# A change to a kernel

A Trainium2 kernel in raw Bass. Each change is traced through the code before it is run; then its result is given, and at the end why.

## The inputs

From the reference program:

~~~python
D_MODEL = 1024
BATCH = 1
SEQ = 256
DEPTH = 1
DEC_BATCH = 8
DEC_SEQ = 4
PAST_LEN = 2048
PAGE_SIZE = 128
D_RNN = D_MODEL
N_GATE_BLOCKS = 8
GATE_BLOCK = D_RNN // N_GATE_BLOCKS
CONV_A_WIDTH = 4
RG_C = 8.0
D_CONF = D_MODEL
CONF_WIDTH = 31
N_EXPERTS = 32
TOP_K = 4
D_EXPERT = D_MODEL
SWIGLU_LIMIT = 7.0
SWIGLU_ALPHA = 1.702
EPS = 1e-6
D_IN = D_RNN + 2 * D_CONF + 2 * D_MODEL
kernel_name = 'hawk_conformer_moe_parallel_step'
_drawn_inputs = setup_inputs
def setup_inputs(seed: int = 0) -> dict:
    key = jax.random.key(seed)
    ks = jax.random.split(key, 40)
    f32 = jnp.float32
    nrm = lambda k, shape, s: jax.random.normal(k, shape, f32) * s
    L = DEPTH
    lam_u = jax.random.uniform(ks[10], (L, D_RNN), f32, minval=0.9, maxval=0.999)
    lam_s = lam_u ** (1.0 / RG_C)
    return {
        'x_prompt': nrm(ks[0], (BATCH, SEQ, D_MODEL), 1.0),
        'x_sample': nrm(ks[1], (DEC_BATCH, DEC_SEQ, D_MODEL), 1.0),
        'state_conv_a': nrm(ks[2], (L, DEC_BATCH, CONV_A_WIDTH - 1, D_RNN), 1.0),
        'state_h': nrm(ks[3], (L, DEC_BATCH, D_RNN), 0.5),
        'state_conf': nrm(ks[4], (L, DEC_BATCH, CONF_WIDTH - 1, D_CONF), 0.5),
        'g_mix': 1.0 + nrm(ks[5], (L, D_MODEL), 0.02),
        'w_in': nrm(ks[6], (L, D_MODEL, D_IN), D_MODEL ** -0.5),
        'w_conv_a': nrm(ks[7], (L, CONV_A_WIDTH, D_RNN), CONV_A_WIDTH ** -0.5),
        'b_conv_a': nrm(ks[8], (L, D_RNN), 0.02),
        'w_rg_a': nrm(ks[9], (L, N_GATE_BLOCKS, GATE_BLOCK, GATE_BLOCK), GATE_BLOCK ** -0.5),
        'b_rg_a': nrm(ks[11], (L, D_RNN), 0.02),
        'w_rg_x': nrm(ks[12], (L, N_GATE_BLOCKS, GATE_BLOCK, GATE_BLOCK), GATE_BLOCK ** -0.5),
        'b_rg_x': nrm(ks[13], (L, D_RNN), 0.02),
        'rg_lambda': jnp.log(lam_s) - jnp.log1p(-lam_s),
        'w_conf_dw': nrm(ks[14], (L, CONF_WIDTH, D_CONF), CONF_WIDTH ** -0.5),
        'b_conf_dw': nrm(ks[15], (L, D_CONF), 0.02),
        'g_conf_ln': 1.0 + nrm(ks[16], (L, D_CONF), 0.02),
        'b_conf_ln': nrm(ks[17], (L, D_CONF), 0.02),
        'w_conf_pw': nrm(ks[18], (L, D_CONF, D_MODEL), D_CONF ** -0.5),
        'b_conf_pw': nrm(ks[19], (L, D_MODEL), 0.02),
        'w_out': nrm(ks[20], (L, D_MODEL, D_MODEL), D_MODEL ** -0.5),
        'g_ffn': 1.0 + nrm(ks[21], (L, D_MODEL), 0.02),
        'w_router': nrm(ks[22], (L, D_MODEL, N_EXPERTS), D_MODEL ** -0.5),
        'b_router': nrm(ks[23], (L, N_EXPERTS), 0.01),
        'w_gate': nrm(ks[24], (L, N_EXPERTS, D_MODEL, D_EXPERT), D_MODEL ** -0.5),
        'b_gate': nrm(ks[25], (L, N_EXPERTS, D_EXPERT), 0.02),
        'w_up': nrm(ks[26], (L, N_EXPERTS, D_MODEL, D_EXPERT), D_MODEL ** -0.5),
        'b_up': nrm(ks[27], (L, N_EXPERTS, D_EXPERT), 0.02),
        'w_down': nrm(ks[28], (L, N_EXPERTS, D_EXPERT, D_MODEL), D_EXPERT ** -0.5),
        'b_down': nrm(ks[29], (L, N_EXPERTS, D_MODEL), 0.02),
        'g_final': 1.0 + nrm(ks[30], (D_MODEL,), 0.02),
    }
def setup_inputs(seed=0):
    import zlib
    import numpy as np
    out = dict(_drawn_inputs(seed))
    spreads = {}
    factors = {'b_rg_a': 12.833,
     'b_conf_ln': 3.131,
     'b_router': 3.109,
     'b_gate': 6.605,
     'b_up': 8.0,
     'b_down': 6.285,
     'g_final': 21.28,
     'b_rg_x': 5.056}
    for name, (base, spread) in spreads.items():
        noise = np.random.default_rng([zlib.crc32(name.encode()), seed]).standard_normal(out[name].shape)
        drawn = base * np.exp(spread * noise) if base else spread * noise
        out[name] = __import__('jax').numpy.asarray(drawn.astype(out[name].dtype))
    for name, factor in factors.items():
        out[name] = (out[name] * factor).astype(out[name].dtype)
    return out
~~~

## The kernel

This version passes the check below. Parts that the changes do not touch are left out, as marked.

~~~python
from contextlib import ExitStack
import numpy as np
import concourse.bass as bass
from concourse import mybir
from concourse.alu_op_type import AluOpType as ALU
ACT = mybir.ActivationFunctionType
F32 = mybir.dt.float32
BF16 = mybir.dt.bfloat16
I32 = mybir.dt.int32
AX_X = mybir.AxisListType.X
P = 128
D = 1024
NT = D // P
T_P = 256
SEQS, STEPS = 8, 4
T_S = SEQS * STEPS
T = T_P + T_S
TILES = 3
T_PAD = TILES * P
KA, KC = 4, 31
HA, HC = KA - 1, KC - 1
E = 32
CAP = 64
EPS = 1e-6
RG_C = 8.0
LIMIT, ALPHA = 7.0, 1.702
W_DW, W_CA, B_CA, B_RA, B_RX, LAM, B_DW, G_LN, B_LN, B_PW = 0, 31, 35, 36, 37, 38, 39, 40, 41, 42
N_PAR = 43
SLOTS = 6
KQ = NT // 2
# ... lines 31 to 36 stand in the diff
OUT_BANKS = (BK_OUT, BK_GU, BK_SEL)
def mixer_jobs():
    jobs = [(f"hn{k}", "v") for k in range(NT)]
    for c in range(NT):
        jobs += [(f"va{c}", "a"), (f"vb{c}", "a")]
        if c == 0:
            jobs += [("par", "v")]
        if c == 1:
            jobs += [("sta", "a")] + [(f"stc{i}", "a") for i in range(4)]
    jobs += [(f"xa{c}", "a") for c in range(NT)]
    jobs += [(f"ga{c}", "a") for c in range(4)]
    jobs += [(f"ga{c}", "a") for c in range(4, NT)]
    jobs += [("gb0", "a"), ("gb1", "a"), ("mean", "v")]
    jobs += [(f"gb{c}", "a") for c in (2, 3, 4)]
    jobs += [("var", "v")]
    for c in range(NT):
        if c == 3:
            jobs += [("gb5", "a")] + [(f"st{h}", "a") for h in range(2)]
        jobs += [(f"r{c}", "a"), (f"i{c}", "a")]
    jobs += [("gb6", "a"), ("gb7", "a")]
    jobs += [(f"pw{c}", "v") for c in range(NT)]
    jobs += [(f"ho{h}", "a") for h in range(2)]
    jobs += [(n, "v") for n in ("out2", "out00", "ht2a", "ht2b", "out01", "logits2", "ht0a", "ht0b", "out10", "logits0",
                                "ht1a", "out11", "ht1b", "logits1", "rank")]
    return jobs
JOBS = mixer_jobs()
JOB = {name: j for j, (name, _) in enumerate(JOBS)}
def emptied_before(j, who):
    return sum(w == who for _, w in JOBS[:j + 1])
def build(nc, A, O):
    with ExitStack() as ctx:
        def sb(name, shape, dt=F32):
            return ctx.enter_context(nc.sbuf_tensor(name, shape, dt))
        def sem(name):
            return ctx.enter_context(nc.semaphore(name))
# ... lines 72 to 81 left out
        slot_no = sb("slot_no", [P, CAP])
        bias_rows = sb("bias_rows", [P, E], BF16)
# ... lines 84 to 96 left out
        rank = sb("rank", [P, TILES, E])
        rnk2 = sb("rnk2", [P, TILES, E])
        counts = sb("counts", [P, E + 1], I32)
        cntf = sb("cntf", [P, E + 1])
        WS = 21504
        ws = sb("ws", [P, WS])
# ... lines 103 to 155 left out
        x_e = take(2 * NT * CAP).rearrange("p (k b s) -> p k b s", b=2, k=NT)
        hid_t_w = take(2 * NT * CAP)
# ... lines 158 to 167 left out
        sel = take(2 * TILES * CAP // 2).bitcast(BF16).rearrange("p (i b s) -> p i b s", b=2, i=TILES)
        sel_w_w = take(TILES * 2 * CAP)
# ... lines 170 to 173 left out
        pick = take(2 * 2 * CAP // 2).bitcast(BF16).rearrange("p (b m s) -> p b m s", b=2, m=2)
        early_down = [w_rg_w[:, 0:D], w_rg_w[:, D:2 * D], ws[:, SLOT + D:SLOT + 2 * D], st_rows[:, :]]
        early_down += [spare[:, k * D:(k + 1) * D] for k in range(4)]
        ps = ctx.enter_context(nc.psum_tensor("ps", [P, 8, 512], F32))
# ... lines 178 to 180 left out
        inv_ps = ps[:, BANKS, 0:T]
# ... lines 182 to 186 left out
        s_gain = sem("g_mix_loaded")
# ... lines 188 to 200 left out
        empt_v = sem("psum_emptied_by_vector")
# ... lines 202 to 220 left out
        s_vsum = sem("tiles_summed")
        s_vsq = sem("squares_summed_over_tiles")
        s_lam = sem("decay_exponent_ready")
        s_lexp = sem("decay_exponential_ready")
        s_sp = sem("decay_scales_ready")
        s_aw = sem("decay_and_tanh_ready")
        s_w = sem("tanh_used")
        s_rtt = sem("root_of_tanh_ready")
        s_hs = sem("states_ready")
        s_ln = sem("layer_norm_ready")
        s_sil = sem("silu_gate_ready")
        s_s = sem("silu_ready")
        s_m = sem("merged_ready")
        s_rep = sem("sample_rows_repeated")
        s_hn = sem("h_factor_ready")
        s_split = sem("h_parts_cast")
        s_rest = sem("h_rest_ready")
        s_low = sem("h_low_parts_ready")
        s_selp = sem("first_pair_selections_ready")
        s_raw = sem("raw_parts_cast")
        s_rawr = sem("raw_rests_ready")
        s_rawl = sem("raw_low_parts_ready")
        s_invb = sem("factor_parts_spread")
        s_fac = sem("slot_factors_ready")
        s_gain = sem("slot_gains_ready")
        s_neg = sem("router_shift_ready")
        s_exp = sem("router_exponentials_ready")
        s_mask = sem("mask_ready")
        s_cnt = sem("counts_ready")
        s_sel = sem("selections_ready")
        s_selw = sem("weighted_selections_ready")
        s_pick = sem("gate_up_bias_picks_ready")
        s_pickd = sem("down_bias_picks_ready")
        s_xg = sem("piece_inputs_gathered")
        s_xe = sem("piece_inputs_in_sbuf")
        s_gc = sem("gate_clamped")
        s_uc = sem("up_clamped")
        s_gu0 = sem("first_gate_up_complete")
        s_dearly = sem("early_down_complete")
        s_last = sem("last_rows_landed")
        s_sig = sem("gate_sigmoid_ready")
        s_prod = sem("gate_up_product_ready")
        s_hid = sem("hidden_ready")
        s_htp = sem("hidden_turned")
        s_hts = sem("hidden_t_in_sbuf")
        s_stp = sem("selection_turned")
        s_sts = sem("selection_t_in_sbuf")
        s_y = sem("piece_output_in_sbuf")
        s_sc = sem("output_spread_to_tokens")
# ... lines 270 to 288 left out
        def cols(t):
            return slice(t // KQ * 512 + t % KQ, (t // KQ + 1) * 512, KQ)
# ... lines 291 to 296 left out
        def later(e, n):
            return 2 if type(e) is not int or e > n else 0
        def gu_chunk(e, q):
            return 6 * e - 3 + q - later(e, EARLY + 1)
        def d_chunk(e, q):
            return 6 * e + 7 + q - later(e, EARLY) - (4 if type(e) is int and e == E - 1 else 0)
# ... lines 303 to 307 left out
        def landed_by(m0, e=0):
# ... lines 309 to 311 left out
            apart = 16 if type(m0) is int and m0 >= N_CHUNKS and slot_of(m0) in (slot_of(N_CHUNKS - 2), slot_of(N_CHUNKS - 1)) else 0
# ... lines 313 to 315 left out
        EV = lambda name: emptied_before(JOB[name], "v")
# ... lines 317 to 319 left out
        def longest(eng):
            eng.wait_ge(s_cnt, 1)
            return eng.value_load(counts[0:1, E:E + 1], min_val=0, max_val=T)
        def more_pieces(eng, most, piece, before=None, after=None):
            with eng.If(most > CAP):
                done = eng.alloc_register("pieces_done")
                eng.reg_mov(done, 0)
                with eng.Fori(1, -(-T // CAP)) as r:
                    if before is not None:
                        before(r)
                    with eng.Fori(0, E) as e:
                        count = eng.value_load(counts[0:1, bass.ds(e, 1)], min_val=0, max_val=T)
                        with eng.If(count > r * CAP):
                            piece(e, eng.snap(done), r)
                            eng.reg_add(done, done, 1)
                if after is not None:
                    after()
        with nc.Block() as block:
            @block.sync
            def _(sp):
                for i in range(2):
                    sp.dma_start(acc[:, i, :], A["x_prompt"][0, i * P:(i + 1) * P, :]).then_inc(s_x[i], 16)
                for n in range(MIX_CHUNKS):
# ... lines 343 to 347 left out
                    if n == 4:
# ... lines 349 to 351 left out
                                     A["w_router"][0].rearrange("(q p k) e -> p q k e", q=2, k=KQ)).then_inc(s_rt, 16)
                        sp.dma_start(b_rt[:], A["b_router"].to_broadcast([P, E])).then_inc(s_rt, 16)
                        sp.dma_start(g_ffn[:].rearrange("p (q k) -> p q k", q=2),
                                     A["g_ffn"][0].rearrange("(q p k) -> p q k", q=2, k=KQ)).then_inc(s_rt, 16)
                    if n >= SLOTS:
                        sp.wait_ge(filled, JOB[LAST_FILL[n - SLOTS]] + 1)
                    for h in range(2):
                        if n < 10:
                            c = w_in_cols(n, h)
                            dst = slot_half(n, h).rearrange("p (k n) -> p k n", k=NT)
                            sp.dma_start(dst, w_in[:, :, c:c + 256]).then_inc(s_va if n + h == 0 else landed[n % SLOTS], 16)
                        elif n < 12:
                            k = 4 * (n - 10) + 2 * h
                            dst = slot_half(n, h).rearrange("p (k n) -> p k n", k=2)
                            sp.dma_start(dst, w_pw[:, k:k + 2, :]).then_inc(landed[n % SLOTS], 16)
                        else:
                            dst = slot_half(n, h).rearrange("p (k n) -> p k n", k=4)
                            cols = slice((n - 12) * 512, (n - 11) * 512)
                            sp.dma_start(dst, w_out[:, 4 * h:4 * h + 4, cols]).then_inc(landed[n % SLOTS], 16)
                def load(e, m, slot, kind, q):
                    if type(m) is int and m < SLOTS:
# ... lines 373 to 378 stand in the diff
                    m = q - 1 if e == 0 else gu_chunk(e, q)
                    load(e, m, slot_of(m), "gu", q)
                load_gu(0, 1)
                def load_early(k):
                    sp.dma_start(early_down[k], w_down[EARLY, k // KQ, :, k % KQ * D:(k % KQ + 1) * D]).then_inc(s_early, 16)
                sp.wait_ge(empt_a, EA("st1"))
                sp.dma_start(flat(O[4][0]), st_rows[0:HC, :]).then_inc(s_st, 16)
                for s in range(SEQS):
                    sp.dma_start(O[7][0][s, HC - STEPS:, :], st_rows[R_VS + s * STEPS:R_VS + (s + 1) * STEPS, :]).then_inc(s_st, 16)
                sp.dma_start(flat(O[2][0]), st_rows[R_XP:R_XS, :]).then_inc(s_st, 16)
                sp.dma_start(flat(O[5][0]), st_rows[R_XS:N_NEW, :]).then_inc(s_st, 16)
                sp.wait_ge(filled, JOB["i7"] + 1)
                for k in range(2):
                    load_early(k)
                sp.wait_ge(s_st, N_ST)
                load_early(3)
                load_gu(0, 2)
                sp.wait_ge(filled, JOB["gb7"] + 1)
                sp.wait_ge(s_hs, 1)
                for h in range(2):
                    sp.dma_start(spare[:, h * HALF:(h + 1) * HALF],
# ... lines 400 to 420 left out
                with sp.Fori(EARLY + 2, E) as e:
                    for q in range(4):
                        load(e, gu_chunk(e, q), slot_of(gu_chunk(EARLY + 2, q)), "gu", q)
# ... lines 424 to 433 left out
                def load_piece(e, n, r):
                    for q in range(6):
                        load(e, N_CHUNKS + 6 * n + q, slot_of(N_CHUNKS + q), "gu" if q < 4 else "d", q % 4)
# ... lines 437 to 443 left out
            def _(pool):
# ... lines 445 to 454 left out
                pool.iota(slot_no[:], [[1, CAP]], base=1, channel_multiplier=0,
                          allow_small_or_imprecise_dtypes=True).then_inc(s_const, 1)
                pool.wait_ge(s_const, 5)
                pool.tensor_tensor(cntf[:, 0:E], ident[:, 0:E], ident[:, E:2 * E], ALU.add).then_inc(s_seed, 1)
                pool.wait_ge(s_seed, 3)
                pool.tensor_tensor(bias_rows[:], cntf[:, 0:E], ident[:, 2 * E:3 * E], ALU.add).then_inc(s_const, 1)
# ... lines 461 to 464 left out
                pool.wait_ge(empt_v, EV("hn7"))
# ... lines 466 to 484 left out
                for c in range(0, NT, 2):
# ... lines 486 to 492 left out
                    if c == 0:
                        pool.wait_ge(empt_v, EV("par"))
# ... lines 495 to 498 left out
                    for cc in (c, c + 1):
                        pool.wait_ge(s_v, 2 * cc + 2)
                        v = vx[:, cc, HC + T_P:].rearrange("p (s t) -> p s t", s=SEQS)
                        w = par[:, cc, W_DW:W_DW + KC].unsqueeze(1).to_broadcast([P, SEQS, KC])
# ... lines 503 to 537 left out
                pool.dma_start(g_fin, A["g_final"].rearrange("(a d) -> a d", a=1).to_broadcast([P, D])).then_inc(s_gfin, 16)
                pool.wait_ge(s_store, N_STORES)
            @block.scalar
            def _(act):
                act.dma_start(acc[0:T_S, 2, :], flat(A["x_sample"])).then_inc(s_x[2], 16)
                act.dma_start(g_mix[:], A["g_mix"][0].rearrange("(p k) -> p k", k=NT)).then_inc(s_gain, 16)
# ... lines 544 to 563 left out
                act.copy(inv_all, inv_ps).then_inc(s_inv_sb, 1)
# ... lines 565 to 600 left out
                act.wait_ge(empt_v, EV("mean"))
# ... lines 602 to 604 left out
                act.wait_ge(empt_v, EV("var"))
# ... lines 606 to 654 left out
                for n, i in enumerate((2, 0)):
                    if i == 2:
                        act.wait_ge(s_rep, 1)
                    else:
                        act.wait_ge(empt_v, EV("out01"))
# ... lines 660 to 663 left out
                def half(c):
                    return slice(c * 512, (c + 1) * 512)
# ... lines 666 to 672 left out
                act.wait_ge(empt_v, EV("out10"))
# ... lines 674 to 676 left out
                act.wait_ge(empt_v, EV("out11"))
# ... lines 678 to 699 left out
                def sigmoid(k):
                    act.wait_ge(s_gc, k + 1)
                    if not (type(k) is int and k == 0):
                        act.wait_ge(s_hid, k)
                    act.activation(sig_e, g_e, ACT.Sigmoid, scale=ALPHA).then_inc(s_sig, 1)
                def selection(g):
                    act.wait_ge(s_stp, g + 1)
                    act.copy(sel_t, ps[:, BK_SEL, 0:T_PAD]).then_inc(s_sts, 1)
                def output(k, d, last_chunk, bk=BK_D):
                    if type(k) is int and k == EARLY:
# ... lines 710 to 712 left out
                    for h in range(2):
                        ins = act.copy(y_e[d * CAP:(d + 1) * CAP, h * 512:(h + 1) * 512], ps[h * CAP:(h + 1) * CAP, bk, :])
# ... lines 715 to 720 left out
                def expert(e, b, pair):
# ... lines 722 to 725 left out
                    if type(e) is not int or e < E - 1:
# ... lines 727 to 738 left out
                def last_output(c, halves, done):
                    act.wait_ge(used, d_chunk(E - 1, c) + 1)
                    for h in halves:
                        ins = act.copy(y_e[CAP:2 * CAP, c * 512 + h * 256:c * 512 + (h + 1) * 256],
                                       ps[h * CAP:(h + 1) * CAP, (BK_X, BK_D)[c], 0:256])
# ... lines 744 to 781 left out
            def _(pe):
                def fill(name):
                    j = JOB[name]
                    if j >= BANKS:
                        if emptied_before(j - BANKS, "a"):
                            pe.wait_ge(empt_a, emptied_before(j - BANKS, "a"))
                        if emptied_before(j - BANKS, "v"):
                            pe.wait_ge(empt_v, emptied_before(j - BANKS, "v"))
# ... lines 790 to 804 left out
                for i in range(TILES):
                    n = min(P, T - i * P)
                    ins = nc.tensor.matmul(inv_ps[:, i * P:i * P + n], ones[0:n, :], inv_diag[0:n, i, 0:n], start=True, stop=True)
# ... lines 808 to 812 left out
                def w_in_job(name, n, h, i):
                    w = slot_half(n, h).rearrange("p (k n) -> p k n", k=NT)
                    z = fill(name)
                    for k in range(NT):
                        if name == "va0":
                            pe.wait_ge(empt_v, EV(f"hn{k}"))
# ... lines 819 to 922 left out
                def logits_half(i, h, z):
                    pe.wait_ge(empt_v, EV(f"ht{i}{'ab'[h]}"))
# ... lines 925 to 951 left out
                for h in range(2):
                    turn_h(0, h, (empt_v, EV(f"out0{h}")))
# ... lines 954 to 957 left out
                for k in range(NT):
                    if k == NT // 2:
                        turn_h(1, 0, (empt_v, EV("out10")))
# ... lines 961 to 965 left out
                turn_h(1, 1, (empt_v, EV("out11")))
                keep_warm(fill("rank"), 2)
                logits_half(1, 1, z).then_inc(filled, 1)
                z = fill("rank")
# ... lines 970 to 978 left out
                def slot_factors(z):
# ... lines 980 to 982 left out
                    nc.tensor.matmul(z, ones_h[0:T_S, :], sel[0:T_S, 2].rearrange("p b s -> p (b s)"),
                                     start=False, stop=True).then_inc(s_fac, 1)
                def gather_half(bk, half):
                    for n in range(4):
                        t = 4 * half + n
                        z = ps[:, bk, n * 2 * CAP:(n + 1) * 2 * CAP]
                        for s in range(3):
                            for i in range(2):
                                nc.tensor.matmul(z, h_split[:, s, i, cols(t)], sel[:, i].rearrange("p b s -> p (b s)"),
                                                 start=(s == 0 and i == 0), stop=False)
                        ins = nc.tensor.matmul(z, h_rows[:, cols(t)], sel[:, 2].rearrange("p b s -> p (b s)"),
                                               start=False, stop=True)
                    ins.then_inc(s_xg, 1)
                def gather(k, b):
                    pe.wait_ge(s_sel, k - 1)
                    pe.wait_ge(s_xe, k)
                    for t in range(NT):
                        z = ps[:, BK_X, t * CAP:(t + 1) * CAP]
# ... lines 1001 to 1006 left out
                def gather_pair(e, half):
                    if half == 0:
                        pe.wait_ge(s_sel, e)
                        if type(e) is int and e == 2:
# ... lines 1011 to 1014 left out
                    gather_half(BK_X, half)
                def gate_up_bias(k, b, m, bk=BK_GU):
                    if m == 0:
                        pe.wait_ge(s_pick, k + 1)
                    if not (type(k) is int and k < 2):
                        pe.wait_ge((s_gc, s_uc)[m], k)
                    for h in range(2):
                        nc.tensor.matmul(ps[h * CAP:(h + 1) * CAP, bk + m, :], pick[:, b, 0, :],
                                         bias[:, m, h * 512:(h + 1) * 512], start=True, stop=False)
                def gate_up_rows(b, q, w, last=False, bk=BK_GU):
                    w = w.rearrange("p (k n) -> p k n", k=KQ)
                    for t in range(KQ):
                        for h in range(2):
                            ins = nc.tensor.matmul(ps[h * CAP:(h + 1) * CAP, bk + q // 2, :], x_e[:, KQ * (q % 2) + t, b, :],
                                                   w[:, t, h * 512:(h + 1) * 512], start=False, stop=(last and t == KQ - 1))
                    return ins
                def gate_up_chunk(b, q, slot, fill, bk=BK_GU, last=None):
                    pe.wait_ge(landed[slot], fill)
                    gate_up_rows(b, q, ring[:, slot, :], q % 2 == 1 if last is None else last, bk).then_inc(used, 1)
                def gate_up(k, b, slots, fills, spread=None, early_waits=None, paired=True):
                    gate_up_bias(k, b, 0)
                    pe.wait_ge(s_xe, k + (2 - b if paired else 1))
                    for q in range(4):
                        if q == 2:
                            gate_up_bias(k, b, 1)
                        gate_up_chunk(b, q, slots[q], fills[q])
                        if spread is not None and q < TILES:
# ... lines 1042 to 1044 left out
                def turn_selection(k, g):
                    pe.wait_ge(s_selw, k + 1)
                    if not (type(g) is int and g == 0):
                        pe.wait_ge(s_sts, g)
                    for i in range(TILES):
                        ins = turn(ps[:, BK_SEL, i * P:(i + 1) * P], sel_w[:, i].rearrange("p d s -> p (d s)"))
                    ins.then_inc(s_stp, 1)
                def hidden_ready(k):
                    pe.wait_ge(s_hid, k + 1)
                    if not (type(k) is int and k == 0):
# ... lines 1055 to 1059 left out
                def down_bias(k, b, bk=BK_D):
                    pe.wait_ge(s_hts, k + 1)
                    pe.wait_ge(s_pickd, k + 1)
                    if not (type(k) is int and k == 0):
# ... lines 1064 to 1067 left out
                    for h in range(2):
                        nc.tensor.matmul(ps[h * CAP:(h + 1) * CAP, bk, :], pick[:, b, 1, :],
                                         bias[:, 2, h * 512:(h + 1) * 512], start=True, stop=False)
                def down_rows(b, k0, rows, bk=BK_D):
                    for k, w in enumerate(rows, k0):
                        for h in range(2):
                            ins = nc.tensor.matmul(ps[h * CAP:(h + 1) * CAP, bk, :], hid_t[:, b, k % KQ, k // KQ, :],
# ... lines 1075 to 1079 left out
                def down(k, b, slots, fills, gathered=None):
                    for q in range(2):
                        if gathered is not None:
# ... lines 1083 to 1085 left out
                        down_chunk(b, q, slots[q], fills[q])
                def spread_tile(k, g, i, rows=P, bk=None):
# ... lines 1088 to 1090 left out
                    if bk is None:
                        bk = BK_OUT
                        if not (type(g) is int and g == 0 and i == 0):
# ... lines 1094 to 1096 left out
                            ins = nc.tensor.matmul(ps[:, bk + h, :], sel_t[0:rows, i * P:(i + 1) * P],
                                                   y_e[0:rows, h * 512:(h + 1) * 512], start=True, stop=True)
                    else:
                        for c in range(4):
                            ins = nc.tensor.matmul(ps[c * T_S:(c + 1) * T_S, bk, 0:256], sel_t[:, 2 * P:T],
                                                   y_e[:, c * 256:(c + 1) * 256], start=True, stop=True)
                    ins.then_inc(s_sc, 1)
                def slots_from(m0, n):
                    return [slot_of(m0 + q) for q in range(n)]
                def fills_from(m0, n, e=0):
                    return [landed_by(m0 + q, e) for q in range(n)]
                assert JOB["rank"] % BANKS not in (BK_X, BK_SEL)
                pe.wait_ge(empt_v, EV("logits1"))
                pe.wait_ge(s_btab, 3)
                keep_warm(ps[:, BK_X, :], 4)
                pe.wait_ge(s_selp, 1)
                pe.wait_ge(s_invb, 4)
                slot_factors(inv_ps[:, 0:2 * CAP])
                pe.wait_ge(s_split, 2 * (TILES - 1))
                pe.wait_ge(s_low, TILES - 1)
                pe.wait_ge(s_raw, 4)
# ... lines 1118 to 1133 stand in the diff
                pe.wait_ge(s_first, 32)
                gate_up_rows(0, 0, first_gu, True).then_inc(s_gu0, 1)
                for q in range(1, 4):
                    gate_up_chunk(1, q, slots[3 + q], fills[3 + q], BK_OUT)
                hidden_ready(0)
                turn_hidden(0)
                down(0, 0, slots_from(d_chunk(0, 0), 2), fills_from(d_chunk(0, 0), 2), 2)
                def ring_place(chunk, e, n, since):
                    if type(e) is int:
                        return slots_from(chunk(e, 0), n), fills_from(chunk(e, 0), n)
                    first = EARLY + 2 if chunk is gu_chunk else EARLY + 1
                    return slots_from(chunk(first, 0), n), fills_from(chunk(first, 0), n, since)
                def expert(e, b, pair, since=None):
                    gate_up(e, b, *ring_place(gu_chunk, e, 4, since),
                            (lambda i: spread_tile(e - 2, pair - 1, i)) if b else None,
                            (lambda: hidden_ready(e - 1)) if b else None)
                    if b == 0:
                        hidden_ready(e - 1)
                        turn_selection(e - 1, pair - 1)
                    turn_hidden(e - 1)
                    if type(e) is not int or e < E - 1:
                        if type(e) is int and e - 1 == EARLY:
# ... lines 1156 to 1171 left out
                slots, fills = ring_place(d_chunk, E - 2, 2, None)
                down_bias(E - 2, 0)
                down_chunk(0, 0, slots[0], fills[0])
# ... lines 1175 to 1177 left out
                down_chunk(0, 1, slots[1], fills[1])
                slots, fills = ring_place(d_chunk, E - 1, 2, None)
                last_ps = (BK_X, BK_D)
                def last_down(c, q):
                    w = ring[:, slots[c], q * HALF:(q + 1) * HALF].rearrange("p (k n) -> p k n", k=KQ)
                    for k in range(KQ):
                        for h in range(2):
                            ins = nc.tensor.matmul(ps[h * CAP:(h + 1) * CAP, last_ps[c], 0:256], hid_t[:, 1, k, q, :],
                                                   w[:, k, h * 256:(h + 1) * 256], start=False, stop=(q == 1 and k == KQ - 1))
                    return ins
                def last_bias(c):
                    for h in range(2):
                        at = c * 512 + h * 256
                        nc.tensor.matmul(ps[h * CAP:(h + 1) * CAP, last_ps[c], 0:256], pick[:, 1, 1, :],
# ... lines 1192 to 1224 left out
                def piece(e, n, r):
# ... lines 1226 to 1233 left out
                    for i in range(TILES):
                        spread_tile(k, g, i, rows=CAP)
                more_pieces(pe, most, piece)
            @block.vector
            def _(dve):
                steps = [0]
                def link(ins):
                    steps[0] += 1
                    ins.then_inc(ord_v, 1)
                    dve.wait_ge(ord_v, steps[0])
                def full(name):
                    dve.wait_ge(filled, JOB[name] + 1)
                    return bank(JOB[name])
# ... lines 1247 to 1256 left out
                def inverse(i, n, sums):
                    m = sums + 3 + i
                    dve.wait_ge(s_root, n if n <= TILES else n + 1)
                    link(V.reciprocal(stat[:, m + 6:m + 7], stat[:, m + 3:m + 4]))
# ... lines 1261 to 1268 left out
                dve.wait_ge(s_gain, 16)
                dve.wait_ge(s_inv_sb, 1)
                for k in range(NT):
                    V.scalar_tensor_tensor(hn[:, k, :], full(f"hn{k}")[:, 0:T], g_mix[:, k:k + 1], inv_all, ALU.mult,
                                           ALU.mult).then_inc(empt_v, 1)
                V.tensor_copy(par[:].rearrange("p c n -> p (c n)"), full("par")[:, 0:NT * N_PAR]).then_inc(empt_v, 1)
                dve.wait_ge(empt_v, EV("par"))
# ... lines 1276 to 1278 left out
                link(V.tensor_scalar(lamw[:, 2, :], lamw[:, 1, :], 2.0, None, ALU.add))
                link(V.reciprocal(lamw[:, 3, :], lamw[:, 2, :]))
                link(V.tensor_tensor(lamw[:, 2, :], lamw[:, 1, :], lamw[:, 3, :], ALU.mult))
                link(V.tensor_tensor(lamw[:, 3, :], lamw[:, 2, :], lamw[:, 2, :], ALU.mult))
                link(V.tensor_scalar(lamw[:, 0, :], lamw[:, 3, :], 1.0 / 17, None, ALU.mult))
                for n in (15, 13, 11, 9, 7, 5, 3):
                    link(V.scalar_tensor_tensor(lamw[:, 0, :], lamw[:, 0, :], 1.0 / n, lamw[:, 3, :], ALU.add, ALU.mult))
                link(V.scalar_tensor_tensor(lamw[:, 0, :], lamw[:, 0, :], 1.0, lamw[:, 2, :], ALU.add, ALU.mult))
                link(V.tensor_scalar(lamw[:, 1, :], lam, -1.0, 0.0, ALU.mult, ALU.max))
                link(V.scalar_tensor_tensor(lamw[:, 2, :], lamw[:, 0, :], 2.0, lamw[:, 1, :], ALU.mult, ALU.add))
# ... lines 1289 to 1308 left out
                with dve.Fori(0, NT // 2) as half:
# ... lines 1310 to 1312 left out
                    for j in range(KC):
                        past = 0
                        if j == KC // 2:
                            dve.wait_ge(s_tap, c + 2)
                            for n in range(2):
                                V.tensor_reduce(vc[:, c + n, T_P:].rearrange("p (s t) -> p s t", s=SEQS),
                                                taps_s[:, n], AX_X, ALU.add).then_inc(s_conv, 1)
# ... lines 1320 to 1339 left out
                mean = full("mean")[:, 0:T].unsqueeze(1).to_broadcast([P, NT, T])
                V.tensor_tensor(vc[:, :, :], vc[:, :, :], mean, ALU.subtract).then_inc(empt_v, 1)
# ... lines 1342 to 1347 left out
                V.tensor_scalar(sg[:, 0, :], full("var")[:, 0:T], EPS, None, ALU.add).then_inc(empt_v, 1)
                convolve_a(6)
                dve.wait_ge(s_root, TILES + 1)
                link(V.reciprocal(sg[:, 0, :], sg[:, 1, :]))
                inv = sg[:, 0, :].unsqueeze(1).to_broadcast([P, NT, T])
                V.tensor_tensor(vc[:, :, :], vc[:, :, :], inv, ALU.mult).then_inc(s_ln, 1)
                dve.wait_ge(s_ln, 1)
                for c in range(NT):
                    dve.wait_ge(s_sil, c + 1)
                    link(V.tensor_scalar(vc[:, c, :], vc[:, c, :], par[:, c, G_LN:G_LN + 1], par[:, c, B_LN:B_LN + 1],
                                         ALU.mult, ALU.add))
                    V.tensor_tensor(vc[:, c, :], vc[:, c, :], silu[c], ALU.mult).then_inc(s_s, 1)
                for h in range(2):
                    k = slice(4 * h, 4 * h + 4)
                    dve.wait_ge(empt_a, EA(f"i{4 * h + 3}"))
                    dve.wait_ge(s_xc, 8 * KA * (h + 1))
                    link(V.tensor_tensor(ig[:, k, :], ig[:, k, :], xc[:, k, :], ALU.mult))
                for h in range(2):
                    k = slice(4 * h, 4 * h + 4)
                    dve.wait_ge(s_aw, 4 * h + 4)
                    V.scalar_tensor_tensor(xc[:, k, :], aa[:, k, :], 1.0, rt[:, k, :], ALU.add, ALU.mult).then_inc(s_w, 1)
                    link(V.scalar_tensor_tensor(ig[:, k, :], aa[:, k, :], 1.0, ig[:, k, :], ALU.add, ALU.mult))
                    dve.wait_ge(s_w, h + 1)
                    link(V.tensor_scalar(aa[:, k, :], xc[:, k, :], -1.0, 1.0, ALU.mult, ALU.add))
                for h in range(2):
                    k = slice(4 * h, 4 * h + 4)
                    dve.wait_ge(s_rtt, h + 1)
                    link(V.tensor_tensor(ig[:, k, :], ig[:, k, :], rt[:, k, :], ALU.mult))
                first = slice(T_P, T, STEPS)
                link(V.tensor_tensor(h0[:], h0[:], aa[:, :, first], ALU.mult))
                link(V.tensor_tensor(ig[:, :, first], ig[:, :, first], h0[:], ALU.add))
                V.memset(aa[:, :, first], 0.0)
                link(V.memset(aa[:, :, 0:1], 0.0))
                V.tensor_tensor_scan(xc_w, xa_w[:, 0:TW], ig_w, 0.0, ALU.mult, ALU.add).then_inc(s_hs, 1)
                dve.wait_ge(s_hs, 1)
                link(V.tensor_tensor(gate_a[:, :, :], gate_a[:, :, :], xc[:, :, :], ALU.mult))
                for c in range(NT):
                    V.scalar_tensor_tensor(mt[:, c, :], full(f"pw{c}")[:, 0:T], par[:, c, B_PW:B_PW + 1], gate_b[:, c, :],
                                           ALU.add, ALU.mult).then_inc(empt_v, 1)
                    dve.wait_ge(empt_v, EV(f"pw{c}"))
# ... lines 1388 to 1390 left out
                def complete(i, halves=(0, 1)):
                    if i == 2:
                        z = full("out2")
# ... lines 1394 to 1396 left out
                        ins.then_inc(empt_v, 1)
                        return
                    for h in halves:
                        a = acc[:, i, h * 512:(h + 1) * 512]
                        V.tensor_tensor(a, full(f"out{i}{h}"), a, ALU.add).then_inc(empt_v, 1)
                def repeat_samples():
                    dve.wait_ge(empt_v, EV("out2"))
# ... lines 1404 to 1409 left out
                def take_turned(i, h):
                    z = full(f"ht{i}{'ab'[h]}")[:, :].rearrange("p (k t) -> p k t", k=4)
                    V.tensor_copy(h_cm[:, 4 * h:4 * h + 4, i * P:(i + 1) * P], z).then_inc(empt_v, 1)
# ... lines 1413 to 1430 left out
                def choose(n, i):
                    dve.wait_ge(s_hn, n + 1)
                    V.scalar_tensor_tensor(lg[:, i, 0:E], full(f"logits{i}")[:, 0:E], stat[:, 21 + i:22 + i], b_rt[:], ALU.mult,
                                           ALU.add).then_inc(empt_v, 1)
                    dve.wait_ge(empt_v, EV(f"logits{i}"))
                    link(V.max(top[:, i, :], lg[:, i, :]))
                    link(V.memset(top[:, i, 4:8], -3.0e38))
                    link(V.match_replace(lgr[:, i, :], top[:, i, :], lg[:, i, :], 3.0e38))
                    V.tensor_scalar(mask_h[:, i, :], lgr[:, i, 0:E], 3.0e38, None, ALU.is_equal).then_inc(s_mask, 1)
                    V.tensor_scalar(stat[:, i:i + 1], top[:, i, 0:1], -1.0, None, ALU.mult).then_inc(s_neg, 1)
                dve.wait_ge(s_rt, 48)
                V.tensor_tensor(w_rt[:], w_rt[:], g_ffn[:, :].unsqueeze(2).to_broadcast([P, NT, E]), ALU.mult)
                V.tensor_copy(tri_s[0:T_S, :].rearrange("p (g t) -> p g t", g=4),
                              tri[0:T_S, 0:T_S].unsqueeze(1).to_broadcast([T_S, 4, T_S]))
                dve.wait_ge(s_store, N_STORES)
                def half(c):
                    return slice(c * 512, (c + 1) * 512)
                def raw_rest(c):
                    dve.wait_ge(s_raw, 2 * c + 1)
                    dve.wait_ge(s_low, TILES - 1)
                    V.tensor_tensor(h_rest[:, half(c)], acc[:, 1, half(c)], h_split[:, 0, 1, half(c)],
                                    ALU.subtract).then_inc(s_rawr, 1)
                def raw_low(c):
# ... lines 1454 to 1459 stand in the diff
                mean_square(2, TILES + 1, 12)
                h_factor(0, 2)
                for h in range(2):
                    take_turned(2, h)
                rest(0, 2)
                complete(0, (1,))
                choose(0, 2)
                mean_square(0, TILES + 2, 12)
                h_factor(1, 0)
                low(0, 2)
                for h in range(2):
                    take_turned(0, h)
                rest(1, 0)
                low(1, 0)
                complete(1, (0,))
                choose(1, 0)
                raw_rest(0)
# ... lines 1477 to 1482 stand in the diff
                raw_rest(1)
                h_factor(2, 1)
                choose(2, 1)
                raw_low(1)
                z = full("rank")
                zr = z[:, 0:TILES * E].rearrange("p (i e) -> p i e", i=TILES)
                dve.wait_ge(s_mask, TILES)
                link(V.scalar_tensor_tensor(rank[:, :, :], zr, 1.0, mask_h[:, :, :], ALU.add, ALU.mult))
                V.tensor_tensor(sel[:, :, :, :],
                                slot_no[:, :].unsqueeze(1).unsqueeze(1).to_broadcast([P, TILES, 2, CAP]),
                                rank[:, :, 0:2].unsqueeze(3).to_broadcast([P, TILES, 2, CAP]), ALU.is_equal).then_inc(s_selp, 1)
                def select(e, b, ranks):
# ... lines 1495 to 1502 stand in the diff
                    for i in range(TILES):
                        ins = V.tensor_scalar(sel_w[:, i, d, :], slot_no[:, :], ranks[:, i, bass.ds(e, 1)],
                                              comb[:, i, bass.ds(e, 1)], ALU.is_equal, ALU.mult)
                    ins.then_inc(s_selw, 1)
                    V.tensor_copy(pick[:, d, 1, :], bias_rows[:, bass.ds(e, 1)].to_broadcast([P, CAP])).then_inc(s_pickd, 1)
                gains = g_ffn[:, :].unsqueeze(2).to_broadcast([P, NT, CAP])
                gains_pair = g_ffn[:, :].unsqueeze(2).to_broadcast([P, NT, 2 * CAP])
                def take_inputs(k, b):
                    dve.wait_ge(s_xg, k + 1)
                    z = ps[:, BK_X, :].rearrange("p (k s) -> p k s", k=NT)
                    V.tensor_tensor(x_e[:, :, b, :], z, gains, ALU.mult).then_inc(s_xe, 1)
                def take_pair(e, half):
                    dve.wait_ge(s_xg, e + (half + 1))
                    z = ps[:, BK_X, :].rearrange("p (k s) -> p k s", k=4)
                    ks = slice(4 * half, 4 * half + 4)
                    V.tensor_tensor(x_e[:, ks].rearrange("p k b s -> p k (b s)"), z, gains_pair[:, ks, :],
                                    ALU.mult).then_inc(s_xe, 1)
                def pair_ps(m, k):
                    bk = BK_OUT if type(k) is int and k == 1 else BK_GU
                    return ps[:, bk + m, :]
                def clamp_gate(k, last_chunk):
                    if type(k) is int and k == 0:
# ... lines 1525 to 1529 left out
                def clamp_up(k, last_chunk):
                    if not (type(k) is int and k == 0):
                        dve.wait_ge(used, last_chunk + 1)
                    V.tensor_scalar(u_e, pair_ps(1, k), LIMIT, -LIMIT, ALU.min, ALU.max).then_inc(s_uc, 1)
                def hidden(k):
                    dve.wait_ge(s_uc, k + 1)
                    dve.wait_ge(s_gc, k + 1)
                    if not (type(k) is int and k == 0):
                        dve.wait_ge(s_htp, k)
                    V.scalar_tensor_tensor(hid, u_e, 1.0, g_e, ALU.add, ALU.mult).then_inc(s_prod, 1)
                    dve.wait_ge(s_prod, k + 1)
                    dve.wait_ge(s_sig, k + 1)
                    V.tensor_tensor(hid, hid, sig_e, ALU.mult).then_inc(s_hid, 1)
                def add_tile(g, i, bk=BK_OUT, whole=False):
                    dve.wait_ge(s_sc, TILES * g + (i + 1))
                    if not (type(g) is int and g == 0):
                        dve.wait_ge(s_add, TILES * g + (i - TILES + 1))
                    if i < 2 or whole:
                        ins = V.tensor_tensor(acc[:, i, :], ps[:, bk:bk + 2, :].rearrange("p h n -> p (h n)"),
                                              acc[:, i, :], ALU.add)
                    else:
                        for c in range(4):
                            a = acc[0:T_S, 2, c * 256:(c + 1) * 256]
                            ins = V.tensor_tensor(a, ps[c * T_S:(c + 1) * T_S, bk, 0:256], a, ALU.add)
                    ins.then_inc(s_add, 1)
# ... lines 1555 to 1574 stand in the diff
                    x = x_e[:, 4 * h:4 * h + 4].rearrange("p k b s -> p k (b s)")
                    V.tensor_tensor(x, ps[:, bk, :].rearrange("p (k s) -> p k s", k=4), x, ALU.mult).then_inc(s_xe, 1)
                take_first(0, 1, BK_X)
                take_first(1, 0, BK_SEL)
                rest(2, 1)
                dve.wait_ge(s_exp, TILES)
                link(V.tensor_tensor(comb[:, :, :], comb[:, :, :], mask_h[:, :, :], ALU.mult))
                link(V.tensor_reduce(stat[:, 3:6], comb[:, :, :], AX_X, ALU.add))
                link(V.tensor_scalar(stat[:, 3:6], stat[:, 3:6], 1.0e-30, None, ALU.max))
                link(V.reciprocal(stat[:, 6:9], stat[:, 3:6]))
                for i in range(TILES):
                    ins = V.tensor_scalar(comb[:, i, :], comb[:, i, :], stat[:, 6 + i:7 + i], None, ALU.mult)
                link(ins)
                low(2, 1)
                clamp_gate(0, None)
                clamp_up(0, None)
                hidden(0)
                pick_gate_up(2, 0)
                for b in range(2):
                    select(2 + b, b, rank)
                select_weighted(0, 0, 0, rank)
                def expert(e, b, pair):
                    adds = b == 1 and not (type(pair) is int and pair == 0)
                    if adds:
# ... lines 1599 to 1607 left out
                    if type(e) is not int or e < E - 2:
                        pick_gate_up(e + 2, b)
                        if b == 0:
                            for n in range(2):
                                select(e + (2 + n), n, rank)
                    select_weighted(e, b, pair, rank)
# ... lines 1614 to 1629 left out
                select_weighted(E - 1, 1, E // 2 - 1, rank)
# ... lines 1631 to 1645 left out
                V.tensor_copy(y_e[CAP:2 * CAP, 768:1024], ps[CAP:2 * CAP, BK_D, 0:256]).then_inc(s_yb, 1)
# ... lines 1647 to 1654 left out
                def next_ranks(r):
                    dve.wait_ge(s_cnt, r)
                    V.tensor_scalar(rnk2[:, :, :], rnk2[:, :, :], -float(CAP), None, ALU.add).then_inc(s_cnt, 1)
                def piece(e, n, r):
                    k = E + n
                    dve.wait_ge(s_cnt, r + 1)
                    select(e, 0, rnk2)
                    pick_gate_up(e, 0)
# ... lines 1663 to 1666 left out
                    select_weighted(e, 0, E // 2 + n, rnk2)
# ... lines 1668 to 1689 left out
def kernel(**inputs):
# ... lines 1691 to 1694 left out
    for name in _INS:
        a = np.ascontiguousarray(inputs[name])
        arrays[f"in_{name}"] = a
        given[name] = nc.dram_tensor(f"in_{name}", a.shape, mybir.dt.from_np(a.dtype), kind="ExternalInput").ap()
    outs = [nc.dram_tensor(f"out_{i}", shape, F32, kind="ExternalOutput").ap() for i, shape in enumerate(_OUTS)]
# ... lines 1700 to 1702 left out
~~~

## The check

Each version is built for the chip and then run in the instruction-level simulator with its race detector on. The run must end, and the outputs must be finite and agree with the reference within bounds. A version can fail by a data race, a semaphore race, a deadlock, NaN or inf, wrong values, a read of memory that it has not written, or a refusal by the build. The simulator fills memory that was never written with NaN and refuses most reads of bytes that still belong to an earlier tile. The race detector takes semaphore waits and drains, with what follows from them, as order. Queue order serves between TensorE's matmuls and transposes, except in the row-tile case below; on another engine it does not order a compute instruction's write after an earlier compute instruction's read, whatever the distance. It also counts as data races, when nothing orders them, two engines on one PSUM bank and 32-partition quadrant, reads included; two matmuls from different row tiles of one tiling mode into one bank and quadrant; and two Pool instructions in which different Q7 cores both read or both write the same 16 partitions, the cores being counted from each operand's start partition. A wait on an engine's compute instruction covers its earlier compute instructions. Most reads of SBUF or PSUM bytes last written under another tensor's name are refused, padding included.

## Change 1, to the kernel above

~~~diff
--- before.py
+++ after.py
@@ -31,6 +31,7 @@
 SLOT = 4096
 MIX_CHUNKS = 14
 EARLY = 8
+FIRST_ORDER = (1, 3, 2)
 TILE_ORDER = (2, 0, 1)
 BK_GU, BK_D, BK_X, BK_SEL, BK_HT, BK_OUT = 0, 2, 3, 4, 5, 6
 BANKS = 7
@@ -373,6 +374,8 @@
                         sp.wait_ge(filled, JOB[LAST_FILL[MIX_CHUNKS - SLOTS + m]] + 1)
                     else:
                         sp.wait_ge(used, m - SLOTS + 1)
+                    if kind == "gu" and type(e) is int and e == 0:
+                        q = FIRST_ORDER[q - 1]
                     src = (w_gate, w_up)[q // 2][e, q % 2] if kind == "gu" else w_down[e, q]
                     sp.dma_start(ring[:, slot, :], src).then_inc(landed[slot], 16)
                 def load_gu(e, q):
@@ -1118,16 +1121,16 @@
                 pe.wait_ge(s_rawl, 2)
                 pe.wait_ge(s_zrow, 1)
                 gather_half(BK_X, 1)
-                gather_half(BK_SEL, 0)
                 pe.wait_ge(empt_v, EV("rank"))
                 slots, fills = slots_from(0, 7), fills_from(0, 7)
                 for m in range(2):
                     gate_up_bias(0, 0, m)
                 pe.wait_ge(s_xe, 1)
-                gate_up_chunk(0, 1, slots[0], fills[0], last=False)
+                for n in range(2):
+                    gate_up_chunk(0, FIRST_ORDER[n], slots[n], fills[n], last=False)
+                gather_half(BK_SEL, 0)
                 pe.wait_ge(s_xe, 2)
-                for q in range(2, 4):
-                    gate_up_chunk(0, q, slots[q - 1], fills[q - 1], last=(q == 3))
+                gate_up_chunk(0, FIRST_ORDER[2], slots[2], fills[2], last=True)
                 for m in range(2):
                     gate_up_bias(1, 1, m, BK_OUT)
                 gate_up_chunk(1, 0, slots[3], fills[3], BK_OUT)
@@ -1454,6 +1457,8 @@
                     dve.wait_ge(s_raw, 2 * c + 2)
                     V.tensor_tensor(h_split[:, 2, 1, half(c)], h_rest[:, half(c)], h_split[:, 1, 1, half(c)],
                                     ALU.subtract).then_inc(s_rawl, 1)
+                def pick_gate_up(e, b):
+                    V.tensor_copy(pick[:, b, 0, :], bias_rows[:, bass.ds(e, 1)].to_broadcast([P, CAP])).then_inc(s_pick, 1)
                 complete(2)
                 repeat_samples()
                 complete(0, (0,))
@@ -1477,6 +1482,8 @@
                 take_turned(1, 0)
                 raw_low(0)
                 complete(1, (1,))
+                for k in range(2):
+                    pick_gate_up(k, k)
                 take_turned(1, 1)
                 dve.wait_ge(s_sq, 2 * TILES)
                 V.tensor_scalar(stat[:, 16:17], stat[:, 13:14], stat[:, 9:10], D * EPS, ALU.add, ALU.add).then_inc(s_ms, 1)
@@ -1495,8 +1502,6 @@
                     for i in range(TILES):
                         ins = V.tensor_scalar(sel[:, i, b, :], slot_no[:, :], ranks[:, i, bass.ds(e, 1)], None, ALU.is_equal)
                     ins.then_inc(s_sel, 1)
-                def pick_gate_up(e, b):
-                    V.tensor_copy(pick[:, b, 0, :], bias_rows[:, bass.ds(e, 1)].to_broadcast([P, CAP])).then_inc(s_pick, 1)
                 def select_weighted(e, d, g, ranks):
                     if d == 0 and not (type(g) is int and g == 0):
                         dve.wait_ge(s_stp, g)
@@ -1555,20 +1560,18 @@
                 def add_output(g, whole=False):
                     for i in range(TILES):
                         add_tile(g, i, whole=whole)
+                z = full("rank")
+                link(V.tensor_copy(cntf[:, 0:E], z[:, TILES * E:(TILES + 1) * E]))
+                link(V.tensor_reduce(cntf[:, E:E + 1], cntf[:, 0:E], AX_X, ALU.max))
+                V.tensor_copy(counts[:, :], cntf[:, :]).then_inc(s_cnt, 1)
+                V.tensor_copy(rnk2[:, :, :], rank[:, :, :]).then_inc(empt_v, 1)
+                dve.wait_ge(empt_v, EV("rank"))
                 dve.wait_ge(s_fac, 1)
                 for h in (1, 0):
                     ks = slice(4 * h, 4 * h + 4)
                     V.tensor_tensor(x_e[:, ks].rearrange("p k b s -> p k (b s)"),
                                     inv_ps[:, 0:2 * CAP].unsqueeze(1).to_broadcast([P, 4, 2 * CAP]), gains_pair[:, ks, :],
                                     ALU.mult).then_inc(s_gain, 1)
-                for k in range(2):
-                    pick_gate_up(k, k)
-                z = full("rank")
-                link(V.tensor_copy(cntf[:, 0:E], z[:, TILES * E:(TILES + 1) * E]))
-                link(V.tensor_reduce(cntf[:, E:E + 1], cntf[:, 0:E], AX_X, ALU.max))
-                V.tensor_copy(counts[:, :], cntf[:, :]).then_inc(s_cnt, 1)
-                V.tensor_copy(rnk2[:, :, :], rank[:, :, :]).then_inc(empt_v, 1)
-                dve.wait_ge(empt_v, EV("rank"))
                 def take_first(n, h, bk):
                     dve.wait_ge(s_xg, n + 1)
                     dve.wait_ge(s_gain, n + 1)
~~~

### Trace

1. The hunks in order.
 - `FIRST_ORDER = (1, 3, 2)` is added.
 - `load` remaps `q` for `e == 0` gate/up chunks, which changes the DRAM source only. Slot and `landed` stay.
 - PE: `gather_half(BK_SEL, 0)` moves below two first-expert chunks, and the chunk order becomes 1, 3, 2.
 - DVE: the definition of `pick_gate_up` moves up. Its first two calls move to before `take_turned(1, 1)`, touching `pick`, `bias_rows` and `s_pick`.
 - DVE: the rank/count block (`cntf`, `counts`, `rnk2`, `s_cnt`, `empt_v`) moves above the two gain writes into `x_e`.

2. Do weights and consumers agree? For `load_gu(0, 1)`, m=0, q=1, source `w_gate[0,1]`. For 2, m=1, q=3, source `w_up[0,1]`. For 3, m=2, q=2, source `w_up[0,0]`. PE takes slots 0, 1, 2 with q=1, 3, 2. Rows are `KQ * (q % 2) + t`: 4..7, 4..7, 0..3. Banks are `BK_GU + q // 2`: 0, 1, 1. All match. A runtime `e` in `load_piece` is not an int, so it is not remapped.

3. Are accumulation flags and counts kept? Both biases use `start=True`. q=1 and q=3 have `last=False`, q=2 closes bank 1, and `gate_up_rows(0, 0, first_gu, True)` closes bank 0. `used` still rises 1, 2, 3 for slots 0, 1, 2, so ring refills keep their meaning.

4. Is `x_e` ready for the early q=3? `take_first(0, 1, BK_X)` writes k=4..7 and increments `s_xe` to 1; q=1 and q=3 read only those. q=2 follows `s_xe` >= 2. This closes.

5. Can it deadlock? PE issues the BK_X gather, then waits `empt_v` for rank, `s_pick` 1 and 2, and `s_xe` 1. DVE gives the picks and rank before any wait on PE's new work. `take_first(0, ...)` needs only `s_xg` 1 and the gains, whose `s_fac` comes earlier on PE. Then PE gathers into BK_SEL, `s_xg` becomes 2, and `take_first(1, ...)` gives `s_xe` 2. No cycle.

6. Are the earlier picks safe? `bias_rows` is written by Pool near its start, and `dve.wait_ge(s_store, N_STORES)` precedes the new read; the lines producing those stores are left out. `pick` is a view of `ws`, and its offset and the other users of those bytes at this time are left out. `full("out11")` has already passed, so mixer matmuls through out11 are over. No printed line shows a conflict.

7. Does the rank block work earlier? `rank` was written through `link`, `cntf` and its maximum are linked, and `empt_v` is waited. The block is self-contained. What also moved are its two links and the `empt_v` wait, which used to stand between the gain writes and `take_first`.

8. Does `dve.wait_ge(s_gain, n + 1)` replace them? `s_gain = sem("g_mix_loaded")` is followed by `s_gain = sem("slot_gains_ready")` in the same `build` scope, before the engine functions run. Both users therefore hold one semaphore. `act.dma_start(g_mix[:], ...).then_inc(s_gain, 16)` raises it to 16, and DVE early waits `s_gain` >= 16. The gain writes make 17 and 18, so the later waits for 1 and 2 have long been met and order nothing.

9. What then orders the gain write before its read? For h=1, DVE writes `x_e[:, 4:8]`, then h=0 writes `x_e[:, 0:4]`, then `take_first(0, 1, BK_X)` reads and overwrites `x_e[:, 4:8]`. Its `s_xg` >= 1 comes from `gather_half(BK_X, 1)`, which does not wait for gains. Before the change, the links after both writes covered them, since a wait on an engine's compute instruction covers its earlier compute instructions. Now no effective wait remains. "VectorE: DVE Perf Modes" of the Trainium skill says DRAIN does not make a same-engine read after write safe, though its measurement found one intervening op enough. The check takes waits and drains as order; `add_tile` likewise waits `s_add` for a write three tiles back.

10. Is the second half exposed too? `s_xg` 2 now follows PE's `s_xe` >= 1, hence `take_first(0, ...)`, which covers both earlier gain writes. That half is ordered.

11. Weighing: order, banks and counts close. The unordered pair on `x_e[:, 4:8]` is present on every schedule, with one instruction between as the only doubt. The forecast is a data race between the h=1 gain write and the first `take_first`.

Verdict before the run: it fails with a data race (chance of passing: 24 in 100).

### Result

The version failed with a data race.

~~~text
RaceCondition: Single-core race (core 0)
READ(ws) without proper synchronization with prior op WRITE(ws) which is DVE instruction #482, but this READ is only synchronized with DVE instructions through #481.
Prior Instruction I-5325 : DVE TensorTensor wait:S[slot_factors_ready]>=1 out=[dt.float32@ws_set+11264:[[21504, 128], [1, 512]]] in=[dt.float32@ps_set+3584:[[4096, 128], [0, 4], [1, 128]], dt.float32@g_ffn_c_set+4:[[8, 128], [1, 4], [0, 128]]] op=AluOpType.mult  update:S[slot_gains_ready]++1
Current Instruction I-5329 : DVE TensorTensor wait:S[slot_gains_ready]>=1 out=[dt.float32@ws_set+11264:[[21504, 128], [1, 512]]] in=[dt.float32@ps_set+1536:[[4096, 128], [1, 512]], dt.float32@ws_set+11264:[[21504, 128], [1, 512]]] op=AluOpType.mult  update:S[piece_inputs_in_sbuf]++1
~~~

## Trying a fix

Steps 8 and 9 found this fault. I-5325 is the h=1 gain write (DVE #482), I-5329 is `take_first(0, 1, BK_X)`; its `slot_gains_ready` >= 1 is met by the g_mix increment, leaving #481 covered. The repair must separate the two semaphores, so that counts 1 and 2 mean gains.

~~~diff
--- before.py
+++ after.py
@@ -244,5 +244,5 @@
         s_invb = sem("factor_parts_spread")
         s_fac = sem("slot_factors_ready")
-        s_gain = sem("slot_gains_ready")
+        s_slot_gain = sem("slot_gains_ready")
         s_neg = sem("router_shift_ready")
         s_exp = sem("router_exponentials_ready")
@@ -1572,8 +1572,8 @@
                     V.tensor_tensor(x_e[:, ks].rearrange("p k b s -> p k (b s)"),
                                     inv_ps[:, 0:2 * CAP].unsqueeze(1).to_broadcast([P, 4, 2 * CAP]), gains_pair[:, ks, :],
-                                    ALU.mult).then_inc(s_gain, 1)
+                                     ALU.mult).then_inc(s_slot_gain, 1)
                 def take_first(n, h, bk):
                     dve.wait_ge(s_xg, n + 1)
-                    dve.wait_ge(s_gain, n + 1)
+                    dve.wait_ge(s_slot_gain, n + 1)
                     x = x_e[:, 4 * h:4 * h + 4].rearrange("p k b s -> p k (b s)")
                     V.tensor_tensor(x, ps[:, bk, :].rearrange("p (k s) -> p k s", k=4), x, ALU.mult).then_inc(s_xe, 1)
~~~

With its own semaphore, the h=1 gain write brings `s_slot_gain` to 1 and the h=0 write to 2, so each `take_first` waits for the half it reads. The g_mix load keeps `s_gain` and its count of 16. Both semaphores were already allocated. A left-out use of the second meaning is unlikely. The remaining risk is a second fault hidden behind this one, such as the earlier writes to `pick` or the later `gather_half(BK_SEL, 0)`; no printed line shows one. Chance of passing: 84 in 100.

The patched version passed the check.

The run confirms that the rebound name left the waits empty: with `s_slot_gain` counted from 0, the check passes. The patch cures the fault and gives up no part of the change. The forecast's view that a left-out use of the second meaning is unlikely guessed at left-out lines; the pass shows no harm from one. The printed lines show no second semaphore name bound twice. Separating the semaphores is not the only repair, as the try's "must" has it: by the printed lines, waits for 17 and 18 on the shared semaphore would also mean the gains. The patched version was not run on a chip.

## Why change 1 failed

The check states the rule: on the Vector engine only waits and drains, with what follows from them, order a read after an earlier write. In the passing kernel the gain waits were already empty. The rank block's two `link` waits and `dve.wait_ge(empt_v, EV("rank"))` stood after the gain writes and covered them. For a chip the case is unclear, since the h=0 write intervenes.

The trace in hindsight. The forecast was right, and steps 8 and 9 decided it. One detail of step 5 is misplaced: before the gather into BK_SEL PE waits only for `s_pick` >= 1. The wait for 2 comes later, in `gate_up_bias(1, 1, 0, BK_OUT)`, after `s_xe` >= 2. DVE gives both picks early, so the step's conclusion stands. The result settles the doubt of step 11: the one intervening DVE instruction does not count as order for the checker. Step 10 agrees with the code, since `s_xg` 2 follows PE's `s_xe` >= 1; no run tests it, because the failing report stops at the first pair and the patched version adds a wait for that half too. Step 6 rested on left-out lines for `s_store` and the place of `pick`; the patched version keeps the earlier picks and passes in the simulator.

To carry over. When a block holding completion waits is moved away from between two accesses to the same bytes, at least one of them a write, recount the waits that remain. Between compute instructions, queue order alone serves only between TensorE's matmuls and transposes, except across row tiles of one tiling mode in one bank and quadrant. Check also that no increment meant for something else already meets a remaining wait, as when one semaphore name is bound twice.
